# Re-cut of the gate-building phase for the two whole tiles: smaller units, a ring of four one-hot slots, one PSUM bank per unit, with counts and interleaving adjusted on all engines

A Trainium2 kernel in raw Bass, reviewed for correctness before it was run.

## The reference

~~~python
import jax, jax.numpy as jnp
from jax import lax
import numpy as np
D_MODEL = 1024
BATCH = 1
SEQ = 128
DEPTH = 1
DEC_BATCH = 1
DEC_SEQ = 512
PAST_LEN = 128
GRID_W = 64
EPS = 1e-6
FOURIER_GROUPS = 8
FOURIER_GROUP_DIM = 128
FOURIER_DIM = FOURIER_GROUPS * FOURIER_GROUP_DIM
D_INNER = 2 * D_MODEL
HEAD_DIM = 64
N_HEADS = D_INNER // HEAD_DIM
N_GROUPS = 4
HEADS_PER_GROUP = N_HEADS // N_GROUPS
D_STATE = 128
GN = N_GROUPS * D_STATE
CONV_DIM = D_INNER + 2 * GN
CONV_W = 5
CHUNK = 128
COL_Z = FOURIER_DIM
COL_XBC = COL_Z + D_INNER
COL_DT = COL_XBC + CONV_DIM
COL_GATE = COL_DT + 2 * N_HEADS
D_IN_PROJ = COL_GATE + 2 * D_MODEL
PEER_HEADS = 8
N_KEYS = 128
N_EXPERTS = N_KEYS * N_KEYS
D_KEY = 256
HALF_KEY = D_KEY // 2
TOPK = 16
TOKEN_BLOCK = 128
kernel_name = 'hybrid_fnet_ssd_peer_diffusion_step'
def _rmsnorm(x, w):
    xf = x.astype(jnp.float32)
    y = xf * lax.rsqrt(jnp.mean(xf * xf, axis=-1, keepdims=True) + EPS)
    return (y * w.astype(jnp.float32)).astype(x.dtype)
def _grid_posemb(rows, dtype):
    r = jnp.repeat(jnp.arange(rows, dtype=jnp.float32), GRID_W)
    col = jnp.tile(jnp.arange(GRID_W, dtype=jnp.float32), rows)
    quarter = D_MODEL // 4
    omega = 1.0 / (10000.0 ** (jnp.arange(quarter, dtype=jnp.float32) / quarter))
    ar = r[:, None] * omega
    ac = col[:, None] * omega
    return jnp.concatenate([jnp.sin(ar), jnp.cos(ar), jnp.sin(ac), jnp.cos(ac)], axis=-1).astype(dtype)
def _fourier_mix(u):
    b, L, _ = u.shape
    ug = u.astype(jnp.float32).reshape(b, L, FOURIER_GROUPS, FOURIER_GROUP_DIM)
    f = jnp.fft.fft2(ug, axes=(1, 3), norm='ortho').real
    return f.reshape(b, L, FOURIER_DIM).astype(u.dtype)
def _centred_dwconv(u, w, bias):
    pad = CONV_W // 2
    L = u.shape[1]
    up = jnp.pad(u, ((0, 0), (pad, pad), (0, 0)))
    out = bias
    for k in range(CONV_W):
        out = out + up[:, k:k + L] * w[k]
    return out
def _ssd_scan(x, dt_raw, Bm, Cm, a_log, dt_bias, d_skip, h0):
    f32 = jnp.float32
    b, L = x.shape[:2]
    nc = L // CHUNK
    dt = jax.nn.softplus(dt_raw.astype(f32) + dt_bias.astype(f32))
    dA = dt * (-jnp.exp(a_log.astype(f32)))
    xf = x.astype(f32)
    xc = (xf * dt[..., None]).reshape(b, nc, CHUNK, N_GROUPS, HEADS_PER_GROUP, HEAD_DIM)
    dAc = dA.reshape(b, nc, CHUNK, N_GROUPS, HEADS_PER_GROUP)
    Bc = Bm.astype(f32).reshape(b, nc, CHUNK, N_GROUPS, D_STATE)
    Cc = Cm.astype(f32).reshape(b, nc, CHUNK, N_GROUPS, D_STATE)
    cs = jnp.cumsum(dAc, axis=2)
    lower = jnp.tril(jnp.ones((CHUNK, CHUNK), dtype=bool))[:, :, None, None]
    seg = cs[:, :, :, None] - cs[:, :, None, :]
    decay_in = jnp.exp(jnp.where(lower, seg, -jnp.inf))
    cb = jnp.einsum('bclgn,bcsgn->bclsg', Cc, Bc)
    y_diag = jnp.einsum('bclsg,bclsgr,bcsgrp->bclgrp', cb, decay_in, xc)
    decay_to_end = jnp.exp(cs[:, :, -1:] - cs)
    chunk_states = jnp.einsum('bctgn,bctgr,bctgrp->bcgrpn', Bc, decay_to_end, xc)
    chunk_decay = jnp.exp(cs[:, :, -1])
    def carry_state(h, inp):
        st, dec = inp
        return h * dec[..., None, None] + st, h
    h_init = h0.astype(f32).reshape(b, N_GROUPS, HEADS_PER_GROUP, HEAD_DIM, D_STATE)
    h_last, h_enter = lax.scan(carry_state, h_init,
                               (jnp.moveaxis(chunk_states, 1, 0), jnp.moveaxis(chunk_decay, 1, 0)))
    h_enter = jnp.moveaxis(h_enter, 0, 1)
    y_off = jnp.einsum('bctgn,bcgrpn,bctgr->bctgrp', Cc, h_enter, jnp.exp(cs))
    y = (y_diag + y_off).reshape(b, L, N_HEADS, HEAD_DIM) + d_skip.astype(f32)[:, None] * xf
    return y, h_last.reshape(b, N_HEADS, HEAD_DIM, D_STATE)
def _ssd_branch(u_z, u_xbc, u_dt, w_conv, b_conv, a_log, dt_bias, d_skip, w_norm, h0):
    b, L = u_xbc.shape[:2]
    xbc = jax.nn.silu(_centred_dwconv(u_xbc, w_conv, b_conv))
    x = xbc[..., :D_INNER].reshape(b, L, N_HEADS, HEAD_DIM)
    Bm = xbc[..., D_INNER:D_INNER + GN].reshape(b, L, N_GROUPS, D_STATE)
    Cm = xbc[..., D_INNER + GN:].reshape(b, L, N_GROUPS, D_STATE)
    rev = lambda t: jnp.flip(t, axis=1)
    y_f, h_f = _ssd_scan(x, u_dt[..., :N_HEADS], Bm, Cm, a_log[0], dt_bias[0], d_skip[0], h0[:, 0])
    y_b, h_b = _ssd_scan(rev(x), rev(u_dt[..., N_HEADS:]), rev(Bm), rev(Cm),
                         a_log[1], dt_bias[1], d_skip[1], h0[:, 1])
    y = (y_f + rev(y_b)).reshape(b, L, D_INNER)
    y = _rmsnorm(y * jax.nn.silu(u_z.astype(jnp.float32)), w_norm).astype(u_z.dtype)
    return y, jnp.stack([h_f, h_b], axis=1)
def _token_mixer(h, h0, w_in, w_conv, b_conv, a_log, dt_bias, d_skip, ssd_norm, w_fourier, w_ssd_out, w_out):
    b, L, _ = h.shape
    proj = h @ w_in
    a_out = _fourier_mix(proj[..., :FOURIER_DIM]) @ w_fourier
    s_y, h_fin = _ssd_branch(proj[..., COL_Z:COL_XBC], proj[..., COL_XBC:COL_DT], proj[..., COL_DT:COL_GATE],
                             w_conv, b_conv, a_log, dt_bias, d_skip, ssd_norm, h0)
    b_out = s_y @ w_ssd_out
    gates = jax.nn.sigmoid(proj[..., COL_GATE:].astype(jnp.float32)).reshape(b, L, 2, D_MODEL)
    merged = (gates[:, :, 0] * a_out.astype(jnp.float32) + gates[:, :, 1] * b_out.astype(jnp.float32)).astype(h.dtype)
    return merged @ w_out, h_fin
def _peer(h, w_query, sub_keys, expert_u, expert_v):
    shape = h.shape
    blocks = h.reshape(-1, TOKEN_BLOCK, D_MODEL)
    def block_fn(xb):
        t = xb.shape[0]
        q = (xb @ w_query).reshape(t, PEER_HEADS, 2, HALF_KEY)
        s = jnp.einsum('thik,hink->thin', q, sub_keys).astype(jnp.float32)
        v_half, i_half = lax.top_k(s, TOPK)
        cand = (v_half[:, :, 0, :, None] + v_half[:, :, 1, None, :]).reshape(t, PEER_HEADS, TOPK * TOPK)
        cand_idx = (i_half[:, :, 0, :, None] * N_KEYS + i_half[:, :, 1, None, :]).reshape(t, PEER_HEADS, TOPK * TOPK)
        top_v, top_pos = lax.top_k(cand, TOPK)
        idx = jnp.take_along_axis(cand_idx, top_pos, axis=-1)
        g = jax.nn.softmax(top_v, axis=-1)
        u = expert_u[idx]
        act = jax.nn.gelu(jnp.einsum('thkd,td->thk', u, xb).astype(jnp.float32))
        v = expert_v[idx]
        return jnp.einsum('thk,thkd->td', (g * act).astype(xb.dtype), v)
    return lax.map(block_fn, blocks).reshape(shape)
def _layer(x, cond, h0, lw):
    (w_ada, b_ada, n_mix_pre, n_mix_post, n_ffn_pre, n_ffn_post, w_in, w_conv, b_conv, a_log, dt_bias,
     d_skip, ssd_norm, w_fourier, w_ssd_out, w_out, peer_query, peer_sub_keys, peer_u, peer_v) = lw
    m = jax.nn.silu(cond.astype(jnp.float32)) @ w_ada.astype(jnp.float32) + b_ada.astype(jnp.float32)
    m = m.astype(x.dtype)[:, None, :]
    shift1, scale1, gate1, shift2, scale2, gate2 = jnp.split(m, 6, axis=-1)
    h = _rmsnorm(x, n_mix_pre) * (1 + scale1) + shift1
    mix, h_fin = _token_mixer(h, h0, w_in, w_conv, b_conv, a_log, dt_bias, d_skip, ssd_norm,
                              w_fourier, w_ssd_out, w_out)
    x = x + gate1 * _rmsnorm(mix, n_mix_post)
    h = _rmsnorm(x, n_ffn_pre) * (1 + scale2) + shift2
    x = x + gate2 * _rmsnorm(_peer(h, peer_query, peer_sub_keys, peer_u, peer_v), n_ffn_post)
    return x, h_fin
def setup_inputs(seed: int = 0) -> dict:
    key = jax.random.key(seed)
    ks = jax.random.split(key, 32)
    f32 = jnp.float32
    nrm = lambda k, shape, s: jax.random.normal(k, shape, f32) * s
    dt0 = jnp.exp(jax.random.uniform(ks[14], (DEPTH, 2, N_HEADS), f32, np.log(1e-3), np.log(1e-1)))
    return {
        'x_prompt': nrm(ks[0], (BATCH, SEQ, D_MODEL), 1.0),
        'x_sample': nrm(ks[1], (DEC_BATCH, DEC_SEQ, D_MODEL), 1.0),
        'state_ssd': nrm(ks[2], (DEC_BATCH, DEPTH, 2, N_HEADS, HEAD_DIM, D_STATE), 0.1),
        'c': nrm(ks[3], (DEC_BATCH, D_MODEL), 1.0),
        'c_ctx': nrm(ks[4], (D_MODEL,), 1.0),
        'w_ada': nrm(ks[5], (DEPTH, D_MODEL, 6 * D_MODEL), 0.3 * D_MODEL ** -0.5),
        'b_ada': nrm(ks[6], (DEPTH, 6 * D_MODEL), 0.02),
        'norm_mix_pre': 1.0 + nrm(ks[7], (DEPTH, D_MODEL), 0.02),
        'norm_mix_post': 1.0 + nrm(ks[8], (DEPTH, D_MODEL), 0.02),
        'norm_ffn_pre': 1.0 + nrm(ks[9], (DEPTH, D_MODEL), 0.02),
        'norm_ffn_post': 1.0 + nrm(ks[10], (DEPTH, D_MODEL), 0.02),
        'w_in': nrm(ks[11], (DEPTH, D_MODEL, D_IN_PROJ), D_MODEL ** -0.5),
        'w_conv': nrm(ks[12], (DEPTH, CONV_W, CONV_DIM), CONV_W ** -0.5),
        'b_conv': nrm(ks[13], (DEPTH, CONV_DIM), 0.02),
        'a_log': jnp.log(jax.random.uniform(ks[15], (DEPTH, 2, N_HEADS), f32, 1.0, 16.0)),
        'dt_bias': dt0 + jnp.log(-jnp.expm1(-dt0)),
        'd_skip': 1.0 + nrm(ks[16], (DEPTH, 2, N_HEADS), 0.1),
        'ssd_norm': 1.0 + nrm(ks[17], (DEPTH, D_INNER), 0.02),
        'w_fourier': nrm(ks[18], (DEPTH, FOURIER_DIM, D_MODEL), FOURIER_DIM ** -0.5),
        'w_ssd_out': nrm(ks[19], (DEPTH, D_INNER, D_MODEL), D_INNER ** -0.5),
        'w_out': nrm(ks[20], (DEPTH, D_MODEL, D_MODEL), D_MODEL ** -0.5),
        'peer_query': nrm(ks[21], (DEPTH, D_MODEL, PEER_HEADS * D_KEY), D_MODEL ** -0.5),
        'peer_sub_keys': nrm(ks[22], (DEPTH, PEER_HEADS, 2, N_KEYS, HALF_KEY), HALF_KEY ** -0.5),
        'peer_u': nrm(ks[23], (DEPTH, N_EXPERTS, D_MODEL), D_MODEL ** -0.5),
        'peer_v': nrm(ks[24], (DEPTH, N_EXPERTS, D_MODEL), D_MODEL ** -0.5),
    }
def reference(x_prompt, x_sample, state_ssd, c, c_ctx, w_ada, b_ada, norm_mix_pre, norm_mix_post,
              norm_ffn_pre, norm_ffn_post, w_in, w_conv, b_conv, a_log, dt_bias, d_skip, ssd_norm,
              w_fourier, w_ssd_out, w_out, peer_query, peer_sub_keys, peer_u, peer_v):
    rows = x_sample.shape[1] // GRID_W
    ctx = x_prompt
    lat = x_sample + _grid_posemb(rows, x_sample.dtype)[None]
    zero_state = jnp.zeros((x_prompt.shape[0], 2, N_HEADS, HEAD_DIM, D_STATE), jnp.float32)
    ctx_states = []
    for l in range(DEPTH):
        lw = (w_ada[l], b_ada[l], norm_mix_pre[l], norm_mix_post[l], norm_ffn_pre[l], norm_ffn_post[l],
              w_in[l], w_conv[l], b_conv[l], a_log[l], dt_bias[l], d_skip[l], ssd_norm[l],
              w_fourier[l], w_ssd_out[l], w_out[l], peer_query[l], peer_sub_keys[l], peer_u[l], peer_v[l])
        ctx, h_ctx = _layer(ctx, c_ctx[None, :], zero_state, lw)
        ctx_states.append(h_ctx.astype(x_prompt.dtype))
        lat, _ = _layer(lat, c, state_ssd[:, l], lw)
    y_prompt = ctx
    y_sample = lat
    new_state_ssd = jnp.stack(ctx_states, axis=1)
    return (y_prompt, y_sample, new_state_ssd)
_drawn_inputs = setup_inputs
def setup_inputs(seed=0):
    import zlib
    import numpy as np
    out = dict(_drawn_inputs(seed))
    spreads = {}
    factors = {'state_ssd': 3.555,
     'norm_mix_post': 4.766,
     'norm_ffn_post': 8.0,
     'd_skip': 2.868,
     'ssd_norm': 4.597}
    for name, (base, spread) in spreads.items():
        noise = np.random.default_rng([zlib.crc32(name.encode()), seed]).standard_normal(out[name].shape)
        drawn = base * np.exp(spread * noise) if base else spread * noise
        out[name] = __import__('jax').numpy.asarray(drawn.astype(out[name].dtype))
    for name, factor in factors.items():
        out[name] = (out[name] * factor).astype(out[name].dtype)
    return out
~~~

## The kernel before

This version failed with a data race:

~~~text
RaceCondition: Single-core race (core 0)
READ(arena) without proper synchronization with prior op WRITE(arena) which is DVE instruction #1978, but this READ is only synchronized with DVE instructions through #1975.
Prior Instruction I-15989 : DVE TensorTensor out=[dt.float32@arena_set+23552:[[51200, 128], [1, 1024]]] in=[dt.float32@shape_consts_set+768:[[896, 128], [0, 8], [1, 128]], dt.float32@arena_set+33616:[[51200, 128], [1, 8], [0, 128]]] op=AluOpType.is_equal  update:S[ieq_done]++1
Current Instruction I-15993 : DVE TensorTensor wait:S[s_out]>=64 out=[dt.float32@arena_set+11264:[[51200, 128], [256, 64], [1, 4]]] in=[dt.float32@arena_set+11264:[[51200, 128], [256, 64], [1, 4]], dt.float32@bank6_set:[[512, 128], [1, 64], [128, 4]]] op=AluOpType.mult  update:S[g_done]++1
~~~

Parts that the change does not touch are left out, as marked.

~~~python
from contextlib import ExitStack, contextmanager
import numpy as np
import concourse.bass as bass
from concourse import mybir
from concourse.bass import ds
F32 = mybir.dt.float32
BF16 = mybir.dt.bfloat16
U32 = mybir.dt.uint32
I32 = mybir.dt.int32
ACT = mybir.ActivationFunctionType
ALU = mybir.AluOpType
AX = mybir.AxisListType
P = 128
D = 1024
KT = D // P
NT = 5
LAT = (NT - 1) * P
TOK = NT * P
HEADS, HD, NG = 32, 64, 4
HG = HEADS // NG
GC = HG * HD
DI = HEADS * HD
TAPS = 5
COL_Z, COL_X = 1024, 3072
COL_B, COL_C = COL_X + DI, COL_X + DI + NG * P
COL_DT = COL_X + DI + 2 * NG * P
COL_GATE = COL_DT + 2 * HEADS
D_IN = COL_GATE + 2 * D
PH, TOPK, NKEY = 8, 16, 128
EPS = 1e-6
GELU_C, GELU_A = float(np.sqrt(2 / np.pi)), 0.044715
NEG = -1e30
LOWEST = -3.0e38
NS = NT * PH
SH1, SC1, GA1, SH2, SC2, GA2 = range(6)
JOB_ADA, JOB_XBC, JOB_U, JOB_TAIL = 0, 12, 20, 22
CTX, LAT4 = (0,), (1, 2, 3, 4)
STAGES = ("GB0", "SO0", "SO1", "GB1", "SO2", "SO3", "WO0", "WO1")
TAIL = ([("c", n) for n in ("Z0", "Z1", "Z2", "Z3", "FO0", "FO1", "GA0", "GA1") + STAGES]
# ... lines 40 to 42 left out
TILES = {"c": CTX, "l": LAT4}
JOB = {job: JOB_TAIL + i for i, job in enumerate(TAIL)}
# ... lines 45 to 51 left out
Q = product_numbers()
# ... lines 53 to 61 left out
G = gate_numbers()
def g_end(who, name):
    return G[who, name] + len(TILES[who])
SQ_Y = {(0, j): j + 1 for j in range(4)}
SQ_Y.update({(t, j): 8 + 4 * j + t - 1 for j in range(4) for t in LAT4})
SQ_M = {(0, 0): 5, (0, 1): 6}
SQ_X = {0: 7}
WO_ORDER = (3, 4, 1, 2)
for n_, t_ in enumerate(WO_ORDER):
    SQ_M[t_, 0], SQ_M[t_, 1], SQ_X[t_] = 24 + 3 * n_, 25 + 3 * n_, 26 + 3 * n_
ROOT_Y = {"c": 1, "l": 4}
ROOT_M, ROOT_N = {0: 2}, {0: 3}
# ... lines 74 to 80 left out
XB_UNITS = 7
EVEN = LAT // 2 + 1
LEAD = 20
CSTEPS = PH * TOPK + LEAD
WITH = {"FO1": (1, 1, 1, 1), "GA0": (1, 1, 1, 1), "GA1": (1, 1, 1, 1), "Z0": (2, 2, 2, 2), "Z1": (2, 2, 2, 2),
        "Z2": (2, 2, 2, 2), "Z3": (2, 2, 2, 2), "GB0": (3, 3, 3, 3), "SO0": (2, 2, 2, 2), "SO1": (2, 2, 2, 2),
        "GB1": (3, 3, 3, 3), "SO2": (2, 2, 2, 2), "SO3": (2, 2, 2, 2), "WO0": (2, 2, 2, 2), "WO1": (2, 2, 2, 2)}
TOPS_AT = {2: 2, 8: 3, 14: 4, 20: 5, 26: 6, 32: 7}
# ... lines 89 to 98 left out
GATES, GATES_DONE, STEPS_DONE = gates_before()
PICKS = PH * TOPK
APART, WHOLE = (1, 2), (3, 4)
GATHERED = 3 * PICKS
U_SLOT = [k % 4 for k in range(PICKS + 32)] + [2 + k % 4 for k in range(PICKS + 32, GATHERED)]
V_SLOT = [k % 4 for k in range(GATHERED)]
def turns(slots):
    seen, number, before = {}, [], []
    for k, slot in enumerate(slots):
        before.append(seen.get(slot, (0, None))[1])
        seen[slot] = (seen.get(slot, (0, None))[0] + 1, k)
        number.append(seen[slot][0])
    return number, before
U_TURN, U_BEFORE = turns(U_SLOT)
V_TURN, V_BEFORE = turns(V_SLOT)
APART_LEAD = 40
ASTEPS = 2 * PICKS + APART_LEAD
CTX_BESIDE = (5, 5, 5, 5, 4, 4, 0, 0)
APART_BESIDE = (0, 0, 0, 0, 0, 4, 8, 8)
APART_TOP_BESIDE = {3: 0, 5: 1, 7: 2}
APART_TOP_AT = {16 * n - 9: n for n in range(3, 2 * PH)}
APART_EARLY = 20
SOFTMAX_AT = 8
UNITS = 32
UNIT = 8
APART_BUILD = [int(u % 8 in (1, 4, 7)) for u in range(UNITS)]
APART_BETWEEN = 104
HALF = NKEY // 2
FIRST_ORDER = list(range(0, 32)) + list(range(56, 64)) + list(range(32, 56))
SECOND_ORDER = list(range(HALF))
NSLOT = 6
BLOCKS = ([("u", i) for i in FIRST_ORDER]
          + [blk for i in SECOND_ORDER for blk in (("v", i), ("u", HALF + i))]
          + [("v", HALF + i) for i in SECOND_ORDER])
B_SLOT = ([n % NSLOT for n in range(HALF)] + [n % NSLOT for n in range(2 * HALF)] + [n % NSLOT for n in range(HALF)])
B_TURN, B_BEFORE = turns(B_SLOT)
B_NUMBER = {blk: n for n, blk in enumerate(BLOCKS)}
U_ORDER = FIRST_ORDER + [HALF + i for i in SECOND_ORDER]
S_NUMBER = {i: n for n, i in enumerate(U_ORDER)}
def after_step(n):
    return 16 * n + 24
START_1 = sum(APART_BESIDE) + APART_EARLY
START_BETWEEN = START_1 + sum(APART_BUILD)
START_LAST = START_BETWEEN + APART_BETWEEN
def gates_of_apart():
    at = {}
    for n in range(2 * PH):
        step = after_step(n)
        if step < START_1:
            where = ("first", 52 + 2 * n)
        elif step < START_BETWEEN:
            where = ("build", (step - START_1) * UNITS // sum(APART_BUILD))
        elif step < START_LAST:
            where = ("between", (step - START_BETWEEN) * HALF // APART_BETWEEN)
        else:
            where = ("last",)
        at.setdefault(where, []).append(PH + n)
    return at
APART_GATES = gates_of_apart()
GROUPS, IN_GROUP = 8, 2 * P // 8
CHUNK = 4
MULT_LAG = 20
def mults_at():
    at = {}
    for n in range(HALF):
        at.setdefault(START_BETWEEN + (MULT_LAG + n) * APART_BETWEEN // HALF, []).append(n)
    return at
MULTS_AT = mults_at()
PAIRS = ((6, 7), (0, 1), (2, 3))
NORM_STEP = max(PICKS + APART_LEAD, START_LAST)
NORM_TOPS = PH + min(n for j, n in APART_TOP_AT.items() if j > NORM_STEP)
RESULT_1_AT = NORM_STEP + 8
BESIDE = {2: 3, 5: 4, 8: 5}
THIRDS = (0, 3, 6, KT)
COPY_AT = {u + 1: i for u, i in BESIDE.items()}
CONV_AT = {2: 2, 4: 3, 7: 4}
SILU_AT = {1: 0, 2: 1, 3: 2, 5: 3, 8: 4}
FOURIER_BESIDE = {0: 3, 1: 4, 2: 5, 3: 6, 4: 7, 6: 8, 8: 9}
TURN = (4, 3, 2, 1, 0)
STATES = [(1, 4), (1, 3), (1, 2), (1, 0), (0, 0), (0, 1), (0, 2), (0, 3)]
def loaded(n):
    slot, turn = n % 2, n // 2
    extra = 0
    if slot == 1 and n >= JOB_XBC:
        extra = min((n - JOB_XBC) // 2 + 1, NG)
    return 16 * (turn + 1 + extra)
# ... lines 185 to 202 left out
def layer_kernel(nc, a, outs):
    y_out, st_out = outs
    with ExitStack() as ctx:
        def sb(name, shape, dt=F32):
            return ctx.enter_context(nc.sbuf_tensor(name, shape, dt))
        def sem(name):
            return ctx.enter_context(nc.semaphore(name))
        bank = [ctx.enter_context(nc.psum_tensor(f"bank{i}", [P, 512], F32)) for i in range(8)]
# ... lines 211 to 230 left out
        KB = 256
        arena = sb("arena", [P, 200 * KB])
        def at(kb, n):
            o = int(kb * KB)
            assert o + n <= 200 * KB, (kb, n)
# ... lines 236 to 242 left out
        Y = Yf.rearrange("p (j t c) -> p j t c", j=4, t=NT)
# ... lines 244 to 249 left out
        BT, CT = at(114.5, TOK), at(117, TOK)
# ... lines 251 to 255 left out
        H = at(165.75, 8 * 512).rearrange("p (d s c) -> p d s c", d=2, s=4)
# ... lines 257 to 264 left out
        FT = at(158, KT * TOK).rearrange("p (k t) -> p k t", k=KT)
# ... lines 266 to 270 left out
        yTc = at(92, 16 * P).rearrange("p (k t) -> p k t", k=16)
        yTl = [at(kb, 4 * LAT).rearrange("p (k t) -> p k t", k=4) for kb in (158, 54, 64, 74)]
        a_c = at(186, D)
        a_l = at(142, 4 * D).rearrange("p (t c) -> p t c", t=4)
# ... lines 275 to 281 left out
        pos1 = at(142, 4 * D).rearrange("p (t c) -> p t c", t=4)
        rows = [[at(kb, D) for kb in two] for two in ((92, 84), (96, 88), (106, 158), (131.25, 162))]
        h2Tc = at(102, KT * P).rearrange("p (k t) -> p k t", k=KT)
        h2a = at(178, 2 * D).rearrange("p (t c) -> p t c", t=2)
        h2Tp = [at(kb, KT * 2 * P).rearrange("p (k t) -> p k t", k=KT) for kb in (52, 150)]
        keys_l = at(60, 16 * P).rearrange("p (i n) -> p i n", i=16)
        qTl = [at(100 + i, 2 * P) for i in range(8)]
# ... lines 289 to 304 left out
            return mix_c if t == 0 else mix_l[:, t - 1, :]
        def x1(t):
            return x1_c if t == 0 else x1_l[:, t - 1, :]
        def row(kind, t):
            return rows[kind][1 if t else 0]
        score_w = at(76, 2 * 16 * P).rearrange("p (t n) -> p t n", t=2)
        score_a = [at(kb, 2 * P) for kb in (*range(142, 150), *range(158, 162), 127.25, 128.25, 129.25, 130.25)]
        urow = [at(kb, D) for kb in (92, 96, 190, 194, 110, 114)]
        vrow = [at(kb, D) for kb in (166, 170, 174, 186)]
        pv_c, pv_a = at(135.25, D), [at(16, D), at(178, D)]
        tables_c = [at(125.75 + 0.5 * i, PICKS) for i in range(3)]
        tables_a = [at(kb, 2 * PICKS) for kb in (198, 199, 108)]
        ij_w = [at(kb, 2 * PICKS).rearrange("p (t n) -> p t n", t=2) for kb in (109, 139.25)]
        d_w = at(140.25, 2 * PICKS).rearrange("p (t n) -> p t n", t=2)
        turned_w = at(131.25, 3 * 2 * P).rearrange("p (w t) -> p w t", w=3)
        hot_i = [at(kb, UNIT * P).rearrange("p (t i) -> p t i", t=UNIT) for kb in (134.25, 118, 92)]
        hot_j = [at(kb, UNIT * P).rearrange("p (t j) -> p t j", t=UNIT) for kb in (36, 40, 96)]
        staged = [at(20 + 8 * i, HALF * IN_GROUP).rearrange("p (i t) -> p i t", i=HALF) for i in range(2)]
        gates_in = [at(131.25 + 4 * i, GROUPS * CHUNK * IN_GROUP).rearrange("p (g i t) -> p g i t", g=GROUPS, i=CHUNK)
                    for i in range(2)]
        blocks = [at(20 + 4 * i, D) for i in range(NSLOT)]
        Aw = at(44, HALF * 2 * P).rearrange("p (i t) -> p i t", i=HALF)
        def entries(which, n, count=1):
            first = PICKS
            got = tables_c[which][:, n:n + count] if n < first else tables_a[which][:, n - first:n - first + count]
            return got.bitcast(I32) if which == 0 else got
        IDX, DTAB, WTAB = range(3)
        scratch = at(118, 6 * KB)
        sw, sw2 = (at(118 + i, 256).rearrange("p (h n) -> p h n", h=2) for i in range(2))
        cand, cand2 = at(120, 256), at(121, 256)
        eq = at(122, 256).bitcast(BF16).rearrange("p (k n) -> p k n", n=TOPK)
        small = at(124, 12 * 32).rearrange("p (i n) -> p i n", i=12)
# ... lines 337 to 344 left out
        esum_a, sums_w = small[:, 11, TOPK:], small[:, 8, TOPK:]
        iota = shp[:, 6, :]
        S = {}
        def s(name):
            if name not in S:
                S[name] = sem(name)
            return S[name]
        NAMES = ("consts_in x_in pos_in w_free tm_full tm_free tr_full tr_free cond_ready ada_rows ada_done coef_ready "
# ... lines 353 to 358 left out
                 "vc_used pv_done out_ready out_done ew_done gw_done tw_full tw_out ieq_done ihot_done jhot_done "
                 "g_full g_done gs_staged gm_done s_full s_out av_done dve act waited")
        for nm in NAMES.split():
            s(nm)
        w_in = [sem("w_slot0_in"), sem("w_slot1_in")]
        u_in = [sem(f"u_slot{i}_in") for i in range(6)]
        v_in = [sem(f"v_slot{i}_in") for i in range(4)]
        staged_out = [sem(f"staged_slot{i}_out") for i in range(2)]
        gates_sem = [sem(f"gates_slot{i}_in") for i in range(2)]
        b_in = [sem(f"block_slot{i}_in") for i in range(NSLOT)]
        gates_far = nc.dram_tensor("gates_far", (GROUPS, P, HALF * IN_GROUP), F32).ap()
        block = ctx.enter_context(nc.Block())
        win = a["w_in"].rearrange("(k p) n -> p k n", p=P)
        CONSTS = ["shp", "sel", "cond", "ada_b", "norms", "ssd_norm", "conv_w", "conv_b", "a_log", "dt_bias", "d_skip"]
        def wait_alone(eng, semaphore, value):
            eng.wait_ge(semaphore, value)
            if not isinstance(value, int):
                eng.sem_inc(s("waited"), 1)
        @block.sync
        def _(sp):
# ... lines 379 to 383 left out
            for i, name in enumerate(("a_log", "dt_bias", "d_skip")):
                sp.dma_start(hrow[:, i, :], a[name].partition_broadcast(P)).then_inc(s("consts_in"), 16)
            def load(n, src, cols, first=False, k=KT, off=0):
                if not first:
                    wait_alone(sp, s("w_free"), n - 1)
                dst = ring[n % 2 if isinstance(n, int) else load.slot]
                dst = dst.rearrange("p (k c) -> p k c", k=k)[:, :, off:off + cols]
                sp.dma_start(dst, src).then_inc(w_in[n % 2 if isinstance(n, int) else load.slot], 16)
            wada = a["w_ada"].rearrange("(k p) n -> p k n", p=P)
            load(0, wada[:, :, 0:512], 512, True)
# ... lines 394 to 427 left out
            def slot_free(n):
# ... lines 429 to 432 left out
                if name[0] == "Q" and who == "c":
                    sp.wait_ge(s("ch_full"), 6 * NG + int(name[1]) + 1)
                elif name[0] == "Q":
                    sp.wait_ge(s("fq_full"), 8 * int(name[1]) + 8)
                elif who == "l" and name[:2] == "WO":
                    sp.wait_ge(s("tm_full"), q_end("l", "WO1"))
# ... lines 439 to 493 left out
            def load_block(n):
                kind, i = BLOCKS[n]
                block_free(n)
                if HALF <= n < HALF + NSLOT and B_SLOT[n] >= 4:
                    sp.wait_ge(s("g_full"), UNITS)
                src = a["peer_ut"][i] if kind == "u" else a["peer_v"][NKEY * i:NKEY * i + NKEY, :]
                sp.dma_start(blocks[B_SLOT[n]], src).then_inc(b_in[B_SLOT[n]], 16)
            far = gates_far.rearrange("g p (i t) -> p g i t", i=HALF)
            def load_gates(c):
                if c >= 2:
                    sp.wait_ge(s("gm_done"), CHUNK * (c - 1))
                sp.dma_start(gates_in[c % 2], far[:, :, CHUNK * c:CHUNK * c + CHUNK, :]).then_inc(gates_sem[c % 2], 16)
            for n in range(HALF):
                load_block(n)
            for q in range(GROUPS):
                sp.wait_ge(s("gs_staged"), 4 * q + 4)
                sp.dma_start(gates_far[q], staged[q % 2].rearrange("p i t -> p (i t)")).then_inc(staged_out[q % 2], 16)
            for q in range(2):
                sp.wait_ge(staged_out[q], 8 * GROUPS)
            chunks = iter(range(HALF // CHUNK))
            for n in range(HALF, len(BLOCKS)):
                load_block(n)
                passed = (n - HALF) // 2 if n < 3 * HALF else HALF + (n - 3 * HALF) // 2
                if n == HALF + NSLOT:
                    load_gates(next(chunks))
                    load_gates(next(chunks))
                if n % 2 and passed >= MULT_LAG + 7 and (passed - MULT_LAG - 7) % CHUNK == 0:
                    c = next(chunks, None)
                    if c is not None:
                        load_gates(c)
            for c in chunks:
# ... lines 525 to 528 left out
        def _(pe):
            for nm in ("y_full",):
                pe.nop().then_inc(s(nm), 1)
            mm = nc.tensor.matmul
            def need(n):
                pe.wait_ge(w_in[n % 2], loaded(n))
            pe.wait_ge(s("cond_ready"), 1)
            pe.wait_ge(s("consts_in"), 16 * len(CONSTS))
            def ada_rows(n, slot, first=False):
                pe.wait_ge(w_in[slot], (n - slot) * 8 + 16)
                if not first:
                    pe.wait_ge(s("ada_rows"), n - 1)
                w = ring[slot].rearrange("p (k c) -> p k c", k=KT)
                for k in range(KT):
                    last = mm(bank[slot][0:2, :], cond[:, k, :], w[:, k, :], start=(k == 0), stop=(k == KT - 1))
                last.then_inc(s("w_free"), 1)
            ada_rows(0, 0, True)
            ada_rows(1, 1, True)
            with pe.Fori(1, 6) as i:
                ada_rows(i * 2, 0)
# ... lines 549 to 554 left out
            def transpose_unit(u, blocks, bk=None):
                if not isinstance(u, int) or u >= 2:
                    pe.wait_ge(s("tr_free"), u - 1)
                b = bank[5 + (u % 2 if bk is None else bk)]
# ... lines 559 to 599 left out
            for d in range(2):
                mm(b7[:, :, 32 * d:32 * d + 32], tri[d], dA[:, :, 32 * d:32 * d + 32], start=True, stop=True)
            mm(bank[0][:, 0:320], ones, dA.rearrange("p t h -> p (t h)"), start=True, stop=True).then_inc(s("cs_full"), 1)
            pe.wait_ge(s("identb_ready"), 1)
            def fourier_tile(q):
# ... lines 605 to 619 left out
            def scan_group(g, overlap):
# ... lines 621 to 637 left out
                for k, (d, c) in enumerate(STATES):
# ... lines 639 to 641 left out
                    if k >= 2:
                        pe.wait_ge(s("st_free"), g * 8 + k - 1)
                    mm(bank[k % 2][:, :], Btok[:, c, :], xd[:, k, :], start=True, stop=True).then_inc(s("st_full"), 1)
                def decay_rows(u):
                    c, hq = divmod(u, 2)
# ... lines 647 to 852 left out
            def queries(half, pair):
                n = query_unit(half, pair)
                if half % 4 == 0 and pair == 0:
                    need(JOB["l", f"Q{half // 4}"])
                if n >= 4:
# ... lines 858 to 860 left out
                for k in range(KT):
                    last = mm(bank[n % 4][:, 0:2 * P], w[:, k, c0:c0 + P], h2Tp[1 - pair][:, k, :],
                              start=(k == 0), stop=(k == KT - 1))
                last.then_inc(s("fq_full"), 1)
            def scores(h):
                for pair in range(2):
# ... lines 867 to 869 left out
                    for t in range(2):
                        for i in range(2):
                            last = mm(bank[4 + (2 * h + pair) % 4][:, (2 * t + i) * P:(2 * t + i + 1) * P],
                                      qTl[query_unit(2 * h + i, pair) % 8][:, t * P:t * P + P], keys_l[:, 2 * h + i, :],
                                      start=True, stop=True)
                    last.then_inc(s("fs_full"), 1)
            pe.wait_ge(s("tm_free"), q_end("l", "WO1"))
# ... lines 877 to 890 left out
            def s_block(i):
# ... lines 892 to 894 left out
                    pe.wait_ge(s("s_out"), n - 1)
                ut = blocks[B_SLOT[number]].rearrange("p (k j) -> p k j", k=KT)
                for k in range(KT):
                    last = mm(bank[4 + n % 2][:, 0:2 * P], ut[:, k, :], h2Tp[1][:, k, :], start=(k == 0), stop=(k == KT - 1))
                last.then_inc(s("s_full"), 1)
            def turn_tables():
                pe.wait_ge(s("gw_done"), 1)
                for w, table in enumerate((ij_w[0], ij_w[1], d_w)):
                    for t in range(2):
                        last = nc.tensor.transpose(bank[6 + w // 2][:, (2 * w + t) % 4 * P:((2 * w + t) % 4 + 1) * P],
                                                   table[:, t, :], ident)
                last.then_inc(s("tw_full"), 1)
            def build_unit(u):
                pe.wait_ge(s("ihot_done"), u + 1)
                pe.wait_ge(s("jhot_done"), u + 1)
                if u >= 3:
                    pe.wait_ge(s("g_done"), 2 * (u - 2))
                    pe.wait_ge(s("gs_staged"), u - 2)
                for t in range(UNIT):
                    last = mm(bank[PAIRS[u % 3][t // 4]][:, P * (t % 4):P * (t % 4) + P], hot_j[u % 3][:, t, :],
                              hot_i[u % 3][:, t, :], start=True, stop=True)
                last.then_inc(s("g_full"), 1)
            def v_block(i):
                number = B_NUMBER["v", i]
                pe.wait_ge(b_in[B_SLOT[number]], 16 * B_TURN[number])
                if i >= HALF:
                    pe.wait_ge(s("gm_done"), i - HALF + 1)
                v = blocks[B_SLOT[number]]
                for t in range(2):
                    for half in range(2):
                        last = mm(bank[2 * t + half][:, :], Aw[:, i % HALF, t * P:t * P + P], v[:, 512 * half:512 * half + 512],
                                  start=(i == 0), stop=(i == NKEY - 1), skip_group_check=True)
                last.then_inc(s("av_done"), 1)
            pe.wait_ge(s("fs_out"), 2 * PH)
            for n, i in enumerate(FIRST_ORDER):
                s_block(i)
                if n == 58:
                    turn_tables()
            pe.wait_ge(s("tw_out"), 1)
            for u in range(UNITS):
                build_unit(u)
            pe.wait_ge(s("g_done"), 2 * UNITS)
            pe.wait_ge(s("gs_staged"), UNITS)
            for i in SECOND_ORDER:
                v_block(i)
                s_block(HALF + i)
            for i in SECOND_ORDER:
                v_block(HALF + i)
        @block.scalar
        def _(act):
            A = nc.scalar.activation
            ch = Chain(act, s("act"))
            act.wait_ge(s("consts_in"), 16 * len(CONSTS))
            A(cond[:], cond[:], ACT.Silu).then_inc(s("cond_ready"), 1)
            A(hrow[:, 0, :], hrow[:, 0, :], ACT.Exp).then_inc(s("nega"), 1)
            def take_ada(n):
                act.wait_ge(s("w_free"), n + 1)
                A(adar[0:2, 512 * n:512 * n + 512], bank[n % 2][0:2, :], ACT.Copy).then_inc(s("ada_rows"), 1)
            for n in range(9):
                take_ada(n)
# ... lines 955 to 972 left out
            def into_cin(g, i):
                act.wait_ge(s("ch_full"), g * 6 + i + 1)
                if i >= 2:
                    act.wait_ge(s("conv_done"), g * 6 + i - 1)
                A(cin[:, i % 2, 2:130], bank[3][:, 0:P], ACT.Copy)
                A(cin[:, i % 2, 134:646], bank[2][:, :], ACT.Copy).then_inc(s("ch_free"), 1)
            def silu(g, i, first=False):
                act.wait_ge(s("conv_done"), g * 6 + i + 1)
                if i == 0 and not first:
                    act.wait_ge(s("tr_full"), g * XB_UNITS + T_XB)
                    act.wait_ge(s("cst_out"), g * 32 + 16)
# ... lines 984 to 991 left out
            def take_fourier(q):
                j, t = divmod(q, NT)
                act.wait_ge(s("tm_full"), q + 1)
                if q == 1:
                    act.wait_ge(s("cst_out"), NG * 32 + 16)
                A(Us[j][:, t, :], bank[2 + q % 2][:, :], ACT.Copy).then_inc(s("tm_free"), 1)
            def scan_exps(g, overlap):
                if overlap:
# ... lines 1000 to 1007 left out
                A(cbT[:, 0:4, :], bank[4][:, :].rearrange("p (t c) -> p t c", t=4), ACT.Copy)
                A(cbT[:, 4, :], bank[7][:, 0:P], ACT.Copy).then_inc(s("cb_done"), 1)
                if overlap:
                    into_cin(g + 1, 2)
# ... lines 1012 to 1092 left out
            def take_odd(f):
                act.wait_ge(s("d2_full"), f + 1)
                if f >= 2:
                    act.wait_ge(s("d2_free"), f - 1)
                A(odds[f % 2], bank[f % 2][:, EVEN:LAT], ACT.Copy).then_inc(s("d2_act"), 1)
            for f in range(KT):
                act.wait_ge(s("d1_full"), f + 1)
                if f >= 2:
                    act.wait_ge(s("d2_full"), f - 1)
                A(Pq[:, f % 2, 0:LAT], bank[5 + f % 2][:, :], ACT.Copy).then_inc(s("d1_act"), 1)
                if f:
                    take_odd(f - 1)
# ... lines 1105 to 1128 left out
            for j in range(4):
                act.wait_ge(s("ch_full"), 6 * NG + j + 1)
                A(qTc[:, 4 * j:4 * j + 4, :], bank[j % 2][:, :].rearrange("p (i t) -> p i t", i=4),
                  ACT.Copy).then_inc(s("ch_free"), 1)
            for u in range(4):
                act.wait_ge(s("sc_full"), u + 1)
                A(score_c[:, 512 * u:512 * u + 512], bank[(2, 3, 4, 7)[u]][:, :], ACT.Copy).then_inc(s("sc_free"), 1)
            for i, t in enumerate(LAT4):
                between("l", "FO1", i)
# ... lines 1138 to 1161 left out
            def take_h2(n):
                t = WO_ORDER[n]
                for h in range(2):
                    u = T_HL + 2 * n + h
                    act.wait_ge(s("tr_full"), u + 1)
                    A(h2Tp[t // 2 - (t % 2 == 0)][:, 4 * h:4 * h + 4, (t + 1) % 2 * P:((t + 1) % 2 + 1) * P],
                      bank[5 + u % 2][:, :].rearrange("p (k t) -> p k t", k=4), ACT.Copy).then_inc(s("tr_free"), 1)
            def norms_of(n):
                t = WO_ORDER[n]
# ... lines 1171 to 1182 left out
            def take_queries(half, pairs=(0, 1)):
                for pair in pairs:
                    n = query_unit(half, pair)
                    act.wait_ge(s("fq_full"), n + 1)
                    if n >= 8:
                        act.wait_ge(s("fs_full"), 2 * ((n - 8) // 4) + 2)
                    A(qTl[n % 8], bank[n % 4][:, 0:2 * P], ACT.Copy).then_inc(s("fq_out"), 1)
            def take_scores(h):
                act.wait_ge(s("fs_full"), 2 * h + 1)
                A(score_w[:, :, 256 * h:256 * h + 256], bank[4 + (2 * h) % 4][:, :].rearrange("p (t n) -> p t n", t=2),
                  ACT.Copy).then_inc(s("fs_out"), 1)
                act.wait_ge(s("fs_full"), 2 * h + 2)
                for t in range(2):
                    last = A(score_a[PH * t + h], bank[4 + (2 * h + 1) % 4][:, 256 * t:256 * t + 256], ACT.Copy)
                last.then_inc(s("fs_out"), 1)
            def tile_norm(n, src, out):
# ... lines 1199 to 1218 left out
            def take_s(n, i):
# ... lines 1220 to 1224 left out
                elif i == 48:
                    act.wait_ge(s("u_used"), PICKS + 30)
                A(Aw[:, i % HALF, :], bank[4 + n % 2][:, 0:2 * P], ACT.Gelu_apprx_tanh).then_inc(s("s_out"), 1)
            for n, i in enumerate(FIRST_ORDER):
                take_s(n, i)
                if n == 30:
                    act.wait_ge(s("vc_used"), PICKS)
                    tile_norm(0, pv_c, h2c)
                if n == 46:
                    act.wait_ge(s("topw_done"), 2 * PH)
                    A(d_w, d_w, ACT.Exp).then_inc(s("ew_done"), 1)
                for item in APART_GATES.get(("first", n), []):
                    gates(item)
                if n == 54:
                    store(0, 1)
            act.wait_ge(s("tw_full"), 1)
            A(turned_w[:, 0:2, :], bank[6][:, :].rearrange("p (w t) -> p w t", w=2), ACT.Copy)
            A(turned_w[:, 2, :], bank[7][:, 0:2 * P], ACT.Copy).then_inc(s("tw_out"), 1)
            act.wait_ge(s("tw_out"), 1)
            def take_gates(u):
                if u >= 8 and u % 4 == 0:
                    act.wait_ge(staged_out[u // 4 % 2], 16 * (u // 8))
                for q in range(2):
                    act.wait_ge(s("g_done"), 2 * u + q + 1)
                    t0 = (UNIT * u + 4 * q) % IN_GROUP
                    last = A(staged[u // 4 % 2][:, :, t0:t0 + 4],
                             bank[PAIRS[u % 3][q]][:, :].rearrange("p (t i) -> p i t", t=4)[:, HALF:, :], ACT.Copy)
                last.then_inc(s("gs_staged"), 1)
            def weigh_i(u):
                act.wait_ge(s("ieq_done"), u + 1)
                for t in range(UNIT):
                    one = hot_i[u % 3][:, t, :]
                    last = A(one, one, ACT.Copy, scale=turned_w[:, 2, UNIT * u + t:UNIT * u + t + 1])
                last.then_inc(s("ihot_done"), 1)
            for u in range(3):
                weigh_i(u)
            for u in range(UNITS):
                take_gates(u)
                if u + 3 < UNITS:
                    weigh_i(u + 3)
                for item in APART_GATES.get(("build", u), []):
                    gates(item)
            for n, i in enumerate(SECOND_ORDER):
                take_s(HALF + n, HALF + i)
                for item in APART_GATES.get(("between", n), []):
                    gates(item)
            for n, item in enumerate(APART_GATES.get(("last",), [])):
                gates(item)
                if n == 0:
                    act.wait_ge(s("vc_used"), 2 * PICKS)
                    act.wait_ge(s("topk_done"), NORM_TOPS)
                    tile_norm(1, pv_a[0], scratch[:, 0:D])
                if n == 2:
                    store(1, 2)
            act.wait_ge(s("vc_used"), 3 * PICKS)
# ... lines 1280 to 1296 left out
        def _(pool):
            TT = nc.gpsimd.tensor_tensor
            with pool.Fori(0, NG) as g:
# ... lines 1300 to 1302 left out
                for k, (d, c) in enumerate(STATES):
                    if k < 4:
                        wait_alone(pool, s("tr_free"), g * XB_UNITS + T_XB + TURN.index(c) + 1)
                    TT(xd[:, k, :].rearrange("p (r w) -> p r w", r=HG), x8[c],
                       dtd[:, c, ds(g * HG + 32 * d, HG)].unsqueeze(2).broadcast_to([P, HG, HD]),
                       ALU.mult).then_inc(s("xd_ready"), 1)
                def decay_dt(u):
                    c, hq = divmod(u, 2)
                    wait_alone(pool, s("e_done"), g * 20 + 2 * u + 2)
                    eb = Ee[:, 2 * (u % 2) + 1]
                    TT(eb, eb, dt_[:, c, ds(g * HG + 32 + 4 * hq, 4)].unsqueeze(2).broadcast_to([P, 4, P]),
                       ALU.mult).then_inc(s("eb_ready"), 1)
                def x_skip(c):
                    wait_alone(pool, s("y_free"), g * NT + c + 1)
                    TT(xD.rearrange("p (r w) -> p r w", r=HG), x8[c],
                       dsum[:, ds(g * HG, HG)].unsqueeze(2).broadcast_to([P, HG, HD]),
                       ALU.mult).then_inc(s("xD_ready"), 1)
                for c in range(NT):
# ... lines 1321 to 1360 left out
            def gate_block(n):
                pool.wait_ge(s("s_out"), HALF + n + 1)
                pool.wait_ge(gates_sem[n // CHUNK % 2], 16 * (n // CHUNK // 2 + 1))
                part = Aw[:, n, :].rearrange("p (g t) -> p g t", g=GROUPS)
                TT(part, part, gates_in[n // CHUNK % 2][:, :, n % CHUNK, :], ALU.mult).then_inc(s("gm_done"), 1)
            rows_of_apart(START_BETWEEN - START_1)
            for j in range(START_BETWEEN, ASTEPS):
# ... lines 1368 to 1371 left out
        def _(dve):
            for nm in ("y_free",):
                dve.nop().then_inc(s(nm), 1)
            V = nc.vector
            TT, TS, STT, CP = V.tensor_tensor, V.tensor_scalar, V.scalar_tensor_tensor, V.tensor_copy
# ... lines 1377 to 1564 left out
            def rstd(cols, n, turn):
                TS(cols, cols, 1.0 / n, EPS, ALU.mult, ALU.add).then_inc(s("var"), 1)
                dve.wait_ge(s("std"), turn)
                ch(V.reciprocal(cols, cols))
            def rstd_y(first, end, turn):
                dve.wait_ge(s("sq_done"), max(SQ_Y[t, 3] for t in range(first, end)))
                cols = stat[:, 30 + first:30 + end]
                ch(V.tensor_reduce(cols, stat[:, 10 + 4 * first:10 + 4 * end].rearrange("p (t j) -> p t j", j=4), AX.X, ALU.add))
# ... lines 1573 to 1772 left out
                        top(PH + APART_TOP_AT[j])
                    if j == RESULT_1_AT:
                        result(1, pv_a[0], row(3, 1), 2, 1)
            def result(t, pv, gain, done, n):
                dve.wait_ge(s("pv_done"), done)
                ch(V.reciprocal(pstat[:, n, 2:3], pstat[:, n, 1:2]))
                ch(STT(pv, pv, pstat[:, n, 2:3], gain, ALU.mult, ALU.mult))
                TT(x1(t), pv, x1(t), ALU.add).then_inc(s("out_ready"), 1)
            def weigh_whole():
                dve.wait_ge(s("ew_done"), 1)
                by_head = d_w.rearrange("p t (h k) -> p (t h) k", h=PH)
                ch(V.tensor_reduce(sums_w, by_head, AX.X, ALU.add))
                ch(V.reciprocal(sums_w, sums_w))
                TT(by_head, by_head, sums_w.unsqueeze(2).broadcast_to([P, 2 * PH, TOPK]), ALU.mult).then_inc(s("gw_done"), 1)
            def equal(u):
                if u >= 3:
                    dve.wait_ge(s("g_full"), u - 2)
                for w, hot, done in ((0, hot_i, "ieq_done"), (1, hot_j, "jhot_done")):
                    if w and u < 2:
                        dve.wait_ge(s("s_full"), HALF)
                    TT(hot[u % 3], iota.unsqueeze(1).broadcast_to([P, UNIT, P]),
                       turned_w[:, w, UNIT * u:UNIT * u + UNIT].unsqueeze(2).broadcast_to([P, UNIT, P]),
                       ALU.is_equal).then_inc(s(done), 1)
            def gate_unit(u):
                dve.wait_ge(s("g_full"), u + 1)
                if u == 0:
                    dve.wait_ge(s("s_out"), HALF)
                for q in range(2):
                    part = Aw[:, :, UNIT * u + 4 * q:UNIT * u + 4 * q + 4]
                    TT(part, part, bank[PAIRS[u % 3][q]][:, :].rearrange("p (t i) -> p i t", t=4)[:, 0:HALF, :],
                       ALU.mult).then_inc(s("g_done"), 1)
            def build():
                for u in range(3):
                    equal(u)
                for u in range(UNITS):
                    apart_steps(APART_BUILD[u])
                    gate_unit(u)
                    if u + 3 < UNITS:
                        equal(u + 3)
            context_steps(4)
            for h in range(PH):
                top(3 * PH + h)
                top(4 * PH + h)
                context_steps(CTX_BESIDE[h])
                if h in APART_TOP_BESIDE:
                    top(PH + APART_TOP_BESIDE[h])
                apart_steps(APART_BESIDE[h])
            result(0, pv_c, row(3, 0), 1, 0)
            apart_steps(SOFTMAX_AT)
            weigh_whole()
            apart_steps(APART_EARLY - SOFTMAX_AT)
            dve.wait_ge(s("tw_out"), 1)
            build()
            apart_steps(ASTEPS)
            result(2, pv_a[1], row(3, 1), 3, 2)
            for t in WHOLE:
# ... lines 1829 to 1831 left out
                for half in range(2):
                    part = slice(512 * half, 512 * half + 512)
                    ch(STT(pv_a[0][:, part], bank[2 * (t - 3) + half][:, :], pstat[:, n, 2:3], row(3, 1)[:, part],
                           ALU.mult, ALU.mult))
                TT(x1(t), pv_a[0], x1(t), ALU.add).then_inc(s("out_ready"), 1)
# ... lines 1837 to 1881 left out
def kernel(**inputs):
# ... lines 1883 to 1886 left out
    args = {k: nc.dram_tensor(f"in_{k}", v.shape, mybir.dt.from_np(v.dtype), kind="ExternalInput").ap()
            for k, v in arrays.items()}
    outs = (nc.dram_tensor("y_out", (TOK, D), F32, kind="ExternalOutput").ap(),
            nc.dram_tensor("state_out", (2, P, DI), F32, kind="ExternalOutput").ap())
# ... lines 1891 to 1896 left out
~~~

## The change

The gate matrices of the two tiles handled expert by expert are built from one-hot products. The change halves the unit from 8 tokens to 4, so 64 units run through four one-hot slots and six single PSUM banks. The one-hot buffers move out of the range that `Aw` occupies, which removes the reported overlap. The semaphore counts, the staging of the far half and the gather steps interleaved with the build are re-derived from the new unit size.

~~~diff
--- before.py
+++ after.py
@@ -118,11 +118,12 @@
 APART_TOP_BESIDE = {3: 0, 5: 1, 7: 2}
 APART_TOP_AT = {16 * n - 9: n for n in range(3, 2 * PH)}
 APART_EARLY = 20
 SOFTMAX_AT = 8
-UNITS = 32
-UNIT = 8
-APART_BUILD = [int(u % 8 in (1, 4, 7)) for u in range(UNITS)]
+UNITS = 64
+UNIT = 4
+HOTS = 4
+APART_BUILD = [int(u % 4 == 1) for u in range(UNITS)]
 APART_BETWEEN = 104
 HALF = NKEY // 2
 FIRST_ORDER = list(range(0, 32)) + list(range(56, 64)) + list(range(32, 56))
 SECOND_ORDER = list(range(HALF))
@@ -163,9 +164,9 @@
     for n in range(HALF):
         at.setdefault(START_BETWEEN + (MULT_LAG + n) * APART_BETWEEN // HALF, []).append(n)
     return at
 MULTS_AT = mults_at()
-PAIRS = ((6, 7), (0, 1), (2, 3))
+GATE_BANKS = (6, 7, 0, 1, 2, 3)
 NORM_STEP = max(PICKS + APART_LEAD, START_LAST)
 NORM_TOPS = PH + min(n for j, n in APART_TOP_AT.items() if j > NORM_STEP)
 RESULT_1_AT = NORM_STEP + 8
 BESIDE = {2: 3, 5: 4, 8: 5}
@@ -316,10 +317,10 @@
         tables_a = [at(kb, 2 * PICKS) for kb in (198, 199, 108)]
         ij_w = [at(kb, 2 * PICKS).rearrange("p (t n) -> p t n", t=2) for kb in (109, 139.25)]
         d_w = at(140.25, 2 * PICKS).rearrange("p (t n) -> p t n", t=2)
         turned_w = at(131.25, 3 * 2 * P).rearrange("p (w t) -> p w t", w=3)
-        hot_i = [at(kb, UNIT * P).rearrange("p (t i) -> p t i", t=UNIT) for kb in (134.25, 118, 92)]
-        hot_j = [at(kb, UNIT * P).rearrange("p (t j) -> p t j", t=UNIT) for kb in (36, 40, 96)]
+        hot_i = [at(kb, UNIT * P).rearrange("p (t i) -> p t i", t=UNIT) for kb in (134.25, 136.25, 118, 120)]
+        hot_j = [at(36 + 2 * i, UNIT * P).rearrange("p (t j) -> p t j", t=UNIT) for i in range(HOTS)]
         staged = [at(20 + 8 * i, HALF * IN_GROUP).rearrange("p (i t) -> p i t", i=HALF) for i in range(2)]
         gates_in = [at(131.25 + 4 * i, GROUPS * CHUNK * IN_GROUP).rearrange("p (g i t) -> p g i t", g=GROUPS, i=CHUNK)
                     for i in range(2)]
         blocks = [at(20 + 4 * i, D) for i in range(NSLOT)]
@@ -505,9 +506,9 @@
                 sp.dma_start(gates_in[c % 2], far[:, :, CHUNK * c:CHUNK * c + CHUNK, :]).then_inc(gates_sem[c % 2], 16)
             for n in range(HALF):
                 load_block(n)
             for q in range(GROUPS):
-                sp.wait_ge(s("gs_staged"), 4 * q + 4)
+                sp.wait_ge(s("gs_staged"), (IN_GROUP // UNIT) * (q + 1))
                 sp.dma_start(gates_far[q], staged[q % 2].rearrange("p i t -> p (i t)")).then_inc(staged_out[q % 2], 16)
             for q in range(2):
                 sp.wait_ge(staged_out[q], 8 * GROUPS)
             chunks = iter(range(HALF // CHUNK))
@@ -906,14 +907,13 @@
                 last.then_inc(s("tw_full"), 1)
             def build_unit(u):
                 pe.wait_ge(s("ihot_done"), u + 1)
                 pe.wait_ge(s("jhot_done"), u + 1)
-                if u >= 3:
-                    pe.wait_ge(s("g_done"), 2 * (u - 2))
-                    pe.wait_ge(s("gs_staged"), u - 2)
+                if u >= 6:
+                    pe.wait_ge(s("gs_staged"), u - 5)
                 for t in range(UNIT):
-                    last = mm(bank[PAIRS[u % 3][t // 4]][:, P * (t % 4):P * (t % 4) + P], hot_j[u % 3][:, t, :],
-                              hot_i[u % 3][:, t, :], start=True, stop=True)
+                    last = mm(bank[GATE_BANKS[u % 6]][:, P * t:P * t + P], hot_j[u % HOTS][:, t, :],
+                              hot_i[u % HOTS][:, t, :], start=True, stop=True)
                 last.then_inc(s("g_full"), 1)
             def v_block(i):
                 number = B_NUMBER["v", i]
                 pe.wait_ge(b_in[B_SLOT[number]], 16 * B_TURN[number])
@@ -932,9 +932,9 @@
                     turn_tables()
             pe.wait_ge(s("tw_out"), 1)
             for u in range(UNITS):
                 build_unit(u)
-            pe.wait_ge(s("g_done"), 2 * UNITS)
+            pe.wait_ge(s("g_done"), UNITS)
             pe.wait_ge(s("gs_staged"), UNITS)
             for i in SECOND_ORDER:
                 v_block(i)
                 s_block(HALF + i)
@@ -1241,28 +1241,27 @@
             A(turned_w[:, 0:2, :], bank[6][:, :].rearrange("p (w t) -> p w t", w=2), ACT.Copy)
             A(turned_w[:, 2, :], bank[7][:, 0:2 * P], ACT.Copy).then_inc(s("tw_out"), 1)
             act.wait_ge(s("tw_out"), 1)
             def take_gates(u):
-                if u >= 8 and u % 4 == 0:
-                    act.wait_ge(staged_out[u // 4 % 2], 16 * (u // 8))
-                for q in range(2):
-                    act.wait_ge(s("g_done"), 2 * u + q + 1)
-                    t0 = (UNIT * u + 4 * q) % IN_GROUP
-                    last = A(staged[u // 4 % 2][:, :, t0:t0 + 4],
-                             bank[PAIRS[u % 3][q]][:, :].rearrange("p (t i) -> p i t", t=4)[:, HALF:, :], ACT.Copy)
-                last.then_inc(s("gs_staged"), 1)
+                first = UNIT * u % IN_GROUP
+                if not first and u * UNIT >= 2 * IN_GROUP:
+                    act.wait_ge(staged_out[u * UNIT // IN_GROUP % 2], 16 * (u * UNIT // IN_GROUP // 2))
+                act.wait_ge(s("g_done"), u + 1)
+                A(staged[u * UNIT // IN_GROUP % 2][:, :, first:first + UNIT],
+                  bank[GATE_BANKS[u % 6]][:, :].rearrange("p (t i) -> p i t", t=UNIT)[:, HALF:, :],
+                  ACT.Copy).then_inc(s("gs_staged"), 1)
             def weigh_i(u):
                 act.wait_ge(s("ieq_done"), u + 1)
                 for t in range(UNIT):
-                    one = hot_i[u % 3][:, t, :]
+                    one = hot_i[u % HOTS][:, t, :]
                     last = A(one, one, ACT.Copy, scale=turned_w[:, 2, UNIT * u + t:UNIT * u + t + 1])
                 last.then_inc(s("ihot_done"), 1)
-            for u in range(3):
+            for u in range(HOTS):
                 weigh_i(u)
             for u in range(UNITS):
                 take_gates(u)
-                if u + 3 < UNITS:
-                    weigh_i(u + 3)
+                if u + HOTS < UNITS:
+                    weigh_i(u + HOTS)
                 for item in APART_GATES.get(("build", u), []):
                     gates(item)
             for n, i in enumerate(SECOND_ORDER):
                 take_s(HALF + n, HALF + i)
@@ -1784,32 +1783,31 @@
                 ch(V.tensor_reduce(sums_w, by_head, AX.X, ALU.add))
                 ch(V.reciprocal(sums_w, sums_w))
                 TT(by_head, by_head, sums_w.unsqueeze(2).broadcast_to([P, 2 * PH, TOPK]), ALU.mult).then_inc(s("gw_done"), 1)
             def equal(u):
-                if u >= 3:
-                    dve.wait_ge(s("g_full"), u - 2)
+                if u >= HOTS:
+                    dve.wait_ge(s("g_full"), u - HOTS + 1)
                 for w, hot, done in ((0, hot_i, "ieq_done"), (1, hot_j, "jhot_done")):
-                    if w and u < 2:
+                    if w and u < HOTS:
                         dve.wait_ge(s("s_full"), HALF)
-                    TT(hot[u % 3], iota.unsqueeze(1).broadcast_to([P, UNIT, P]),
+                    TT(hot[u % HOTS], iota.unsqueeze(1).broadcast_to([P, UNIT, P]),
                        turned_w[:, w, UNIT * u:UNIT * u + UNIT].unsqueeze(2).broadcast_to([P, UNIT, P]),
                        ALU.is_equal).then_inc(s(done), 1)
             def gate_unit(u):
                 dve.wait_ge(s("g_full"), u + 1)
                 if u == 0:
                     dve.wait_ge(s("s_out"), HALF)
-                for q in range(2):
-                    part = Aw[:, :, UNIT * u + 4 * q:UNIT * u + 4 * q + 4]
-                    TT(part, part, bank[PAIRS[u % 3][q]][:, :].rearrange("p (t i) -> p i t", t=4)[:, 0:HALF, :],
-                       ALU.mult).then_inc(s("g_done"), 1)
+                part = Aw[:, :, UNIT * u:UNIT * u + UNIT]
+                TT(part, part, bank[GATE_BANKS[u % 6]][:, :].rearrange("p (t i) -> p i t", t=UNIT)[:, 0:HALF, :],
+                   ALU.mult).then_inc(s("g_done"), 1)
             def build():
-                for u in range(3):
+                for u in range(HOTS):
                     equal(u)
                 for u in range(UNITS):
                     apart_steps(APART_BUILD[u])
                     gate_unit(u)
-                    if u + 3 < UNITS:
-                        equal(u + 3)
+                    if u + HOTS < UNITS:
+                        equal(u + HOTS)
             context_steps(4)
             for h in range(PH):
                 top(3 * PH + h)
                 top(4 * PH + h)
~~~

## The check

The check is the build for the chip, then a run in the instruction-level simulator with its race detector on. The run must end, and the outputs must be finite and agree with the reference within bounds. The ways it can end:

A. it passes
B. a data race: two accesses to the same memory (SBUF, PSUM or DRAM) that nothing orders, a PSUM bank conflict among them
C. a semaphore race: a wait that different increments can meet, or an increment or clear that is not ordered with a wait and can change what the wait sees
D. deadlock or hang: instructions wait on each other for ever, whether the build finds the cycle, the simulator stops, or the run times out
E. NaN or inf turns up in an output or on the way
F. wrong values: finite, but they differ from the reference by more than the check allows
G. a read of memory that was never written or still holds another tile's data, or an access out of bounds
H. the build refuses the kernel: no space, an operand or instruction that the hardware rules do not allow, or a check of the builder such as low-precision accumulation
I. the chip stops the program with an error

## The review, before the run

**Old race.** `Aw = at(44, HALF * 2 * P)` covers 44 to 108 kb. The old third slots at 92 and 96 lay inside it. The new `hot_j` covers 36 to 44. The new `hot_i` covers 134.25 to 138.25 and 118 to 122. None of these touch `Aw`, so the reported race is gone.

**One-hot ring.** `equal(u)` waits `g_full >= u - HOTS + 1`, so unit u-4 has been multiplied before its slot is rewritten. ACT's in-place scaling is ordered through `ieq_done`, `ihot_done` and `g_full`. `hot_j` lies on block slots 4 and 5. The first four units wait `s_full >= HALF`, and reloading those slots waits `g_full >= UNITS`. Safe.

**PSUM.** `GATE_BANKS` has six banks and none is 4 or 5. Reuse waits `gs_staged >= u - 5`, which means `take_gates(u-6)` is finished. That in turn waited `g_done`, so the DVE read is covered too. DVE reads a bank before ACT does. `v_block` starts after `g_done` and `gs_staged` reach 64. Four 128-column products fill exactly one bank. Safe.

**Staging.** Eight units make a group, and SP waits `8 * (q + 1)`. Slot reuse at u = 16, 24, 32 waits for 16, 16, 32, which is right. Each staging semaphore ends at 64, matching `8 * GROUPS`.

**Deadlock.** Four units are primed. Unit 4 needs `gate_unit(0)` and unit 6 needs `take_gates(0)`; both can proceed. Pool takes its step count from `START_BETWEEN - START_1`, so it follows the new total.

**Shapes and numerics.** `[P, 64, 4]` matches on both sides of the multiply and the copy. The arithmetic is unchanged.

**Interleaved gather steps: the place to trust least.** `START_1 = sum(APART_BESIDE) + APART_EARLY` is 20 + 20 = 40. The old `APART_BUILD` had 12 ones, so the build held steps 40 to 51. The new `u % 4 == 1` over 64 units has 16 ones, so it holds steps 40 to 55.

`APART_TOP_AT = {16 * n - 9: n ...}` has keys 39, 55, 71 and so on. The old window fell between 39 and 55 and contained no top-k. The new window contains 55. Step 40 runs at u = 1 and step 55 at u = 61, so `top(PH + 4)` now runs on DVE just before `gate_unit(61)`.

The body of `top` is not shown. Its working buffers appear to be `sw`, `sw2` at 118 and 119 and `cand`, `cand2` at 120 and 121. Those are exactly `hot_i[2]` and `hot_i[3]`. At u = 61 those slots hold units 62 and 63, which `equal` wrote after `gate_unit(58)` and `gate_unit(59)`.

The last build wait DVE has passed is `g_full >= 61`, from `gate_unit(60)`. That covers units 0 to 60 only. ACT's `weigh_i(62)` and `weigh_i(63)`, and PE's reads in `build_unit(62)` and `build_unit(63)`, are ordered after DVE's earlier `equal` calls. Nothing orders them before the scratch writes of `top`.

Other waits in a gather step concern row DMAs and the gates of earlier picks. ACT's only gate item inside the build falls at u = 0, so it cannot supply the order. The old message shows that same-engine pairs are checked.

If the timing went badly, the one-hot rows would also be corrupted, but the detector should report the overlap first. Tops from step 71 on come after `gate_unit(63)` has waited `g_full >= 64`, so they are safe.

Chances: A 8%, B 83%, C 1%, D 2%, E 1%, F 3%, G 1%, H 1%, I 0%.

Forecast: B.

## The result

The version failed with a data race.

~~~text
RaceCondition: Single-core race (core 0)
WRITE(arena) without proper synchronization with prior op READ(arena) which is PE instruction #3782, but this WRITE is only synchronized with PE instructions through #3775.
Prior Instruction I-5041 :  PE Matmult out=[dt.float32@bank0_set+256:[[512, 128], [1, 128]]] in=[dt.float32@arena_set+30464:[[51200, 128], [1, 128]], dt.float32@arena_set+10496:[[51200, 128], [1, 128]]] start_tensor_calc=True stop_tensor_calc=True tile_size=(128, 128) tile_position=(0, 0) 
Current Instruction I-16482 : DVE MatchReplace out=[dt.float32@arena_set+30464:[[51200, 128], [1, 128]]] in=[dt.float32@arena_set+31744:[[51200, 128], [1, 8]], dt.float32@arena_set+37376:[[51200, 128], [1, 128]]] imm_value=-3e+38  update:S[dve]++1
~~~

## The repair

A later version passed the same check. Against the failing version:

~~~diff
--- before.py
+++ after.py
@@ -116,19 +116,19 @@
 CTX_BESIDE = (5, 5, 5, 5, 4, 4, 0, 0)
 APART_BESIDE = (0, 0, 0, 0, 0, 4, 8, 8)
 APART_TOP_BESIDE = {3: 0, 5: 1, 7: 2}
 APART_TOP_AT = {16 * n - 9: n for n in range(3, 2 * PH)}
 APART_EARLY = 20
 SOFTMAX_AT = 8
 UNITS = 64
 UNIT = 4
 HOTS = 4
-APART_BUILD = [int(u % 4 == 1) for u in range(UNITS)]
+APART_BUILD = [int(u % 5 == 1) for u in range(UNITS)]
 APART_BETWEEN = 104
 HALF = NKEY // 2
 FIRST_ORDER = list(range(0, 32)) + list(range(56, 64)) + list(range(32, 56))
 SECOND_ORDER = list(range(HALF))
 NSLOT = 6
 BLOCKS = ([("u", i) for i in FIRST_ORDER]
           + [blk for i in SECOND_ORDER for blk in (("v", i), ("u", HALF + i))]
           + [("v", HALF + i) for i in SECOND_ORDER])
 B_SLOT = ([n % NSLOT for n in range(HALF)] + [n % NSLOT for n in range(2 * HALF)] + [n % NSLOT for n in range(HALF)])
~~~

## Why

**The overlap.** The change places two of the four one-hot slots at `hot_i = [at(kb, UNIT * P)... for kb in (134.25, 136.25, 118, 120)]`. Each slot holds 512 words, so slot 2 covers 118 to 120 and slot 3 covers 120 to 122. The top-k scratch is in the same place: `sw, sw2` at 118 and 119, and `cand, cand2 = at(120, 256), at(121, 256)`. The sharing is legal only if no top-k runs while slot 2 or slot 3 is live.

**The schedule.** `APART_TOP_AT = {16 * n - 9: n ...}` has keys 39, 55, 71 and so on. Steps 0 to 39 run before `build()`: `sum(APART_BESIDE)` is 20 and `APART_EARLY` is 20. The version before had 12 ones in `APART_BUILD`, so steps 40 to 51 ran inside the build and no key fell there. The new `int(u % 4 == 1)` over 64 units has 16 ones, at u = 1, 5, ..., 61, so steps 40 to 55 run inside. Step 55 comes at u = 61, and with it `top(PH + 4)`, ahead of `gate_unit(61)`.

**The order of events.** `equal(62)` and `equal(63)` ran after `gate_unit(58)` and `gate_unit(59)` and filled slots 2 and 3. The latest build wait DVE has passed is `g_full >= 61`, in `gate_unit(60)`. It covers PE units 0 to 60. Units 62 and 63 may still be unread.

**The message against the code.**
- The write goes to 30464 = 119 × 256, which is `sw2`.
- Its input 37376 = 146 × 256 is `score_a[4]`, and 31744 = 124 × 256 is `small`. Both fit `top(PH + 4)`.
- The prior matmul reads the same 30464, which is row t = 2 of `hot_i[2]`, and 10496, which is row t = 2 of `hot_j[2]`. It writes `bank0` at 256, the columns of t = 2.
- Slot 2 means u % 4 = 2. Bank 0 is `GATE_BANKS[2]`, so u % 6 = 2. Unit 62 satisfies both.
- From the last matmul of unit 60 to row 2 of unit 62 is 4 + 3 = 7 matmuls, and 3782 − 3775 = 7. The ordering DVE holds ends exactly at unit 60.

**The repair.** The one changed line is `APART_BUILD = [int(u % 5 == 1) for u in range(UNITS)]`. It has 13 ones, at u = 1, 6, ..., 61, so steps 40 to 52 run inside the build. `START_BETWEEN` falls from 56 to 53. Step 55 moves into `apart_steps(ASTEPS)` after `build()`. By then `gate_unit(63)` has waited `g_full >= 64`, so PE has read every one-hot slot. PE itself had waited `ihot_done` for every unit, so ACT's in-place scaling is covered as well.

This is a true cure, because a real semaphore wait now stands between the reads and the scratch writes. It does not separate the buffers. The scratch and the two slots still overlap, and this pair stays apart only while no key of `APART_TOP_AT` falls in 40 to 52.

The constants derived from `START_BETWEEN`, such as `MULTS_AT` and part of `APART_GATES`, shift with the line. They have no part in this race. `NORM_STEP` stays at 168, since `START_LAST` goes from 160 to 157.

**Not settled.** The tool printed only this pair. Whether it would also have reported ACT's writes or unit 63's reads is not shown. The body of `top` is left out. The printed `MatchReplace` shows a write to `sw2`; which other scratch it writes, and in what order, is not shown.

## On a chip

It can do harm, depending on timing: if DVE reaches step 55 before PE has multiplied units 62 and 63, values of the top-k scratch can replace their one-hot rows and the gates of those tokens can come out wrong, and nothing in the code shown would report it. This rests on the code, where no wait orders the two, and on the Trainium skill's page "Trainium Architecture — The Big Picture", which says engines run in parallel and unsynchronised access to the same memory is a real hazard. No run on a chip is shown.

## The review in hindsight

The review named the fault and its letter. The deciding step was the count: "The new `u % 4 == 1` over 64 units has 16 ones, so it holds steps 40 to 55", set beside the key 55 of `APART_TOP_AT`. It then placed `top(PH + 4)` at u = 61, found units 62 and 63 in slots 2 and 3, and fixed DVE's last wait at `g_full >= 61`. The tool's gap of seven PE instructions agrees with that.

One flaw is real. The paragraph on the one-hot ring ends "Safe." after checking only the ring's own users and the block slots; the paragraph before it had checked `Aw`. The scratch at 118 to 122 was checked against `hot_i` only later, under the gather steps. That paragraph taken alone would have cleared the very buffer that failed.

## What to carry to other kernels

When buffers share an address range by taking turns in time, any change to a step count or an interleaving pattern can bring the two users together. Recompute which step numbers fall into the window and compare them with every table keyed by step number. Then take the last semaphore value the writing engine has waited for and see whether it covers every earlier read and write of each slot it overwrites. A retuned schedule can move the step behind an existing wait; check that this wait covers those accesses, and check again whenever the counts change.
